# A change to a kernel

A Trainium2 kernel in raw Bass for eight cores. Each change is traced through the code before it is run; then its result is given, and at the end why.

## The inputs

From the reference program:

~~~python
D_MODEL = 1024
BATCH = 8
SEQ = 2048
DEPTH = 1
DEC_BATCH = 128
DEC_SEQ = 4
PAST_LEN = 16384
PAGE_SIZE = 128
N_META = 16
POOL_WINDOWS = (2, 4, 8, 16)
N_POOL_GROUPS = len(POOL_WINDOWS)
POOL_W = D_MODEL // 2
POOL_GC = POOL_W // N_POOL_GROUPS
POOL_BUF = max(POOL_WINDOWS) - 1
CONV_W = D_MODEL - POOL_W
CONV_HEADS = 4
CONV_K = 3
CONV_BUF = CONV_K - 1
MIX_W = POOL_W + CONV_W
IN_W = POOL_W + 3 * CONV_W
D_FF = 4 * D_MODEL
EPS = 1e-6
kernel_name = "hymba_pool_shortconv_decode_step"
def setup_inputs(seed: int = 0) -> dict:
    key = jax.random.key(seed)
    ks = jax.random.split(key, 16)
    f32 = jnp.float32
    n = lambda k, s, sc: jax.random.normal(k, s, f32) * sc
    return {
        "x_prompt": n(ks[0], (BATCH, SEQ, D_MODEL), 1.0),
        "x_sample": n(ks[1], (DEC_BATCH, DEC_SEQ, D_MODEL), 1.0),
        "state_pool": n(ks[2], (DEPTH, DEC_BATCH, POOL_BUF, POOL_W), 1.0),
        "state_conv": n(ks[3], (DEPTH, DEC_BATCH, CONV_BUF, CONV_W), 1.0),
        "meta_tokens": n(ks[4], (N_META, D_MODEL), 1.0),
        "norm1_g": 1.0 + n(ks[5], (DEPTH, D_MODEL), 0.05),
        "w_in": n(ks[6], (DEPTH, D_MODEL, IN_W), D_MODEL ** -0.5),
        "pool_w": n(ks[7], (DEPTH, N_POOL_GROUPS, POOL_GC, POOL_GC), POOL_GC ** -0.5),
        "pool_scale": 1.0 + n(ks[8], (DEPTH, POOL_W), 0.1),
        "conv_w": n(ks[9], (DEPTH, CONV_K, CONV_W), CONV_K ** -0.5),
        "w_out": n(ks[10], (DEPTH, MIX_W, D_MODEL), MIX_W ** -0.5),
        "norm2_g": 1.0 + n(ks[11], (DEPTH, D_MODEL), 0.05),
        "w1": n(ks[12], (DEPTH, D_MODEL, D_FF), D_MODEL ** -0.5),
        "w2": n(ks[13], (DEPTH, D_FF, D_MODEL), D_FF ** -0.5),
        "final_g": 1.0 + n(ks[14], (D_MODEL,), 0.05),
    }
~~~

## The kernel

This version passes the check below. Parts that the changes do not touch are left out, as marked.

~~~python
import contextlib
import numpy as np
import concourse.bass as bass
import concourse.mybir as mybir
from concourse.bass_utils import run_bass_kernel_spmd
F32 = mybir.dt.float32
BF16 = mybir.dt.bfloat16
U8 = mybir.dt.uint8
ALU = mybir.AluOpType
AF = mybir.ActivationFunctionType
N_CORES = 8
D = 1024
# ... lines 13 to 18 left out
POOL_WIN = (2, 4, 8, 16)
PROMPT_COLS = (448, 464, 464, 448, 224)
NG = len(PROMPT_COLS)
LAST = NG - 1
SKIP = tuple(NMETA if g == 0 else 0 for g in range(NG))
CSKIP = tuple(NMETA - 2 if g == 0 else 0 for g in range(NG))
# ... lines 25 to 27 left out
NB = max(N_IN)
H = 16
UL = H + max(PROMPT_COLS)
NBLK = 4
NSTEP = NBLK * NG
# ... lines 33 to 37 left out
class Engine:
    def __init__(self, queue):
        self.queue = queue
        self.passed = {}
    def wait_ge(self, sem, count):
        if count > self.passed.get(id(sem), 0):
            self.queue.wait_ge(sem, count)
            self.passed[id(sem)] = count
def build_nc():
    nc = bass.Bass("TRN2", target_bir_lowering=False)
    def din(name, shape):
        return nc.dram_tensor(name, list(shape), F32, kind="ExternalInput").ap()
    def dout(name, shape):
        return nc.dram_tensor(name, list(shape), F32, kind="ExternalOutput").ap()
# ... lines 52 to 95 left out
    ONES = carve(128 * 2, BF16)
# ... lines 97 to 138 left out
    A2 = [carve(8 * NB * 2, BF16, "p (c n) -> p c n", c=8, at=o) for o in A2_OFF]
    MD1_OFF = MD_OFF + 8 * NB * 2
    WS1 = [{j: wtile(R2 + (3 * u + q) * 2048) for q, j in enumerate((1, 2, 4))} for u in range(2)]
    SPLIT = [carve(2 * 256 * 2, BF16, "p (k f) -> p k f", k=2, at=o) for o in (R2 + 16384, MD1_OFF + 6144)]
    WS2 = [{1: wtile(R2 + 12288), 2: wtile(R2 + 14336), 4: wtile(MD1_OFF)}, {1: wtile(MD1_OFF + 2048), 2: wtile(MD1_OFF + 4096)}]
    assert R2 + 16384 + 1024 <= A2_OFF[0] and MD1_OFF + 6144 + 1024 <= CV_OFF
    HALF = 4 * (NB // 2) * 2
    ASUM_OFF, XSUM_OFF, RT_OFF = CV_OFF, CV_OFF + 3 * HALF, CV_OFF + 6 * HALF
    RT = [carve(NB * 4, F32, at=RT_OFF + j * NB * 4) for j in range(4)]
    assert RT_OFF + 4 * NB * 4 <= cur[0]
    RB = [carve(2 * NB * 4, F32, "p (t n) -> p t n", t=2, at=MD1_OFF + i * 2 * NB * 4) for i in range(2)]
    S3L = [[wtile(R0 + (2 * layer + u) * 2048) for u in range(2)] for layer in range(2)]
    RBL = [carve(2 * NB * 4, F32, "p (t n) -> p t n", t=2, at=R0 + 8192 + i * 2 * NB * 4) for i in range(2)]
    SQL = [carve(2 * NB * 4, F32, "p (t n) -> p t n", t=2, at=H2_OFF[0] + i * 2 * NB * 4) for i in range(2)]
    ACCL = carve(2 * NB * 4, F32, "p (t n) -> p t n", t=2, at=H2_OFF[1])
    HIL, LOL = (carve(NB * 2, BF16, at=H2_OFF[1] + 2 * NB * 4 + i * NB * 2) for i in range(2))
    RSL = carve(NB * 4, F32, at=H2_OFF[1] + 2 * NB * 4 + 2 * NB * 2)
    assert 4 * NB * 4 <= 8 * N_IN[0] * 2 and 4 * NB * 4 <= 8 * N_IN[1] * 2
    HIN, LON = (carve(NB * 2, BF16, at=R0 + 8192 + i * NB * 2) for i in range(2))
    RSN = carve(NB * 4, F32, at=R0 + 8192 + 2 * NB * 2)
    def squares(v):
        n = M_OUT[v % 5]
        at = [H2_OFF[0], H2_OFF[0] + 2 * NB * 4, H2_OFF[1], H2_OFF[1] + 2 * NB * 4]
        if v == 11:
            at = [H2_OFF[2], at[2], H2_OFF[2] + 2 * NB * 4, at[3]]
        return [carve(2 * n * 4, F32, "p (t n) -> p t n", t=2, at=o) for o in at]
    TSQ = carve(2 * M_OUT[LAST] * 4, F32, "p (t n) -> p t n", t=2, at=RT_OFF)
    OUT = [carve(8 * TM * 4, F32, "p (k n) -> p k n", k=8, at=H2_OFF[2 + i]) for i in range(2)]
    WIN0K = WIN[0].rearrange("p c k e -> p (c k e)").rearrange("p (k c e) -> p k c e", k=8, c=4)
    SQ4 = (SQ[0], SQ[1], ACC, CV0)
    psall = nc.alloc_psum_tensor("psall", [128, 4096], F32).ap()
    PSP = [psall[:, i * 1024:(i + 1) * 1024].rearrange("p (t n) -> p t n", t=2) for i in range(4)]
    def ubuf(g):
        return U1 if g == 1 else UB
    def cvbuf(g, p):
        return CVL[:, 2 * p:2 * p + 2, :] if g == LAST else (CV0, CV1)[p]
    def xcols(g, k0, k1):
        return X[g][:, k0:k1, SKIP[g]:]
    def xhalves(g):
        h = M_OUT[g] // 2
        return [[H2[g][:, 4 * k:4 * k + 4, SKIP[g] + c * h:SKIP[g] + (c + 1) * h] for c in range(2)] for k in range(2)]
    def ahalves(i):
        h = M_OUT[i % NG] // 2
        return [[A2[i % 2][:, 4 * k:4 * k + 4, c * h:(c + 1) * h] for c in range(2)] for k in range(2)]
    def sums_at(off, g):
        h = M_OUT[g] // 2
        return [carve(4 * h * 2, BF16, "p (k n) -> p k n", k=4, at=off + j * 4 * h * 2) for j in range(4 if g == LAST else 3)]
    def xsums(i):
        t = sums_at(XSUM_OFF, i % NG)
        return {1: t[0], 2: t[1], 4: t[2], 3: t[3] if i % NG == LAST else xhalves(i % NG)[0][1]}
    def asums(i):
        t = sums_at(ASUM_OFF, i % NG)
        return {1: t[0], 2: t[1], 4: t[2], 3: ahalves(i)[0][1]}
    def w1q(b, u):
        return [[W1H[b % 2][h][:, 4 * k:4 * k + 4, 256 * u:256 * u + 256] for k in range(2)] for h in range(2)]
    def w2q(u):
        return [[W2B[:, 2 * h + u, 4 * k:4 * k + 4, :] for k in range(2)] for h in range(2)]
    def w1s(b, u, j):
        return [WS1[u][j] if j != 3 else w1q(b, u)[1][0] if b < NBLK - 1 else S3L[0][u]]
    def w2s(b, u, j):
        if j == 3:
            return [w2q(u)[1][0] if b < NBLK - 1 else S3L[1][u]]
        return SPLIT if (u, j) == (1, 4) else [WS2[u][j]]
    def rows(pieces, k):
        return pieces[0][:, k, :] if len(pieces) == 1 else pieces[k // 2][:, k % 2, :]
    def stats(v):
        if v in (10, 11):
            return squares(v)[1:], squares(v)[0], HIN, LON, RSN
        return (SQ, ACC, HI, LO, RS) if v < 10 else (SQL, ACCL, HIL, LOL, RSL)
    def square_at(v, j):
        sq, acc, hi, lo, rs = stats(v)
        return acc if j == 0 else sq[j - 1] if v in (10, 11) else sq[j % 2]
    def four(kind, i):
        return [(kind, i, p) for p in range(4)]
    def two(kind, g):
        return [(kind, g, p) for p in range(2)]
    ROUND = (two("u", 0) + two("u", 1) + two("c", 0) + two("h", 0) + [("c", 1, 0), ("b", 0, 0), ("c", 1, 1), ("b", 0, 1)] + two("h", 1) + four("o", 0)
             + two("b", 1) + four("o", 1) + two("u", 2) + two("c", 2) + two("h", 2) + two("b", 2) + two("u", 3) + two("c", 3) + two("h", 3) + two("b", 3)
             + four("o", 2) + two("u", 4) + two("c", 4) + two("h", 4) + four("o", 3) + two("b", 4) + four("f", 0) + four("o", 4) + four("f", 1))
    DORDER = {i: (0, 1, 2, 3) if i == 18 else (0, 2, 1, 3) for i in DOWN8}
    for i in range(NSTEP - 3):
        ROUND += [("D", i, u) for u in range(2)] if i in DOWN7 else [("d", i, p) for p in DORDER[i]]
        ROUND += [("U", i + 2, u) for u in range(2)]
# ... lines 222 to 228 stand in the diff
            lo, hi = (3 * p + 2, 3 * p) if uses // 2 % 2 == 0 else (3 * p, 3 * p + 2)
            uses += 1
# ... lines 231 to 237 stand in the diff
                BEFORE[unit + (first,)] = [held[q]] if q in held else []
                held[q] = unit + (first,)
            continue
        if kind == "d":
            q = DPLACE[g][DORDER[g].index(p)]
        elif kind == "f" and g in FPLACE:
            q = FPLACE[g][p]
        else:
            q, turn = turn % 3, turn + 1
        PLACE[unit] = q
        BEFORE[unit] = list(dict.fromkeys(held[j] for j in (2 * q, 2 * q + 1) if j in held))
        held[2 * q] = held[2 * q + 1] = unit
        reach[2 * q] = reach[2 * q + 1] = (TM if (kind, g) in (("f", NSTEP - 1), ("f", NSTEP)) else M_OUT[g % NG] if kind in "odf"
                                           else N_IN[g] - {"u": 0, "c": CSKIP[g], "h": CSKIP[g], "b": SKIP[g]}[kind])
    def pair(kind, g, p):
        return PLACE[kind, g, p]
    def bank(kind, i, u, first):
        return psall[:, 512 * BANKS[kind, i, u][first]:512 * BANKS[kind, i, u][first] + M_OUT[i % NG]]
    def ups(i):
        return 2 * sum(j < i for j in UP7)
    def downs(i):
        return 2 * sum(j < i for j in DOWN7)
    def plain(i):
        return 4 * sum(j < i for j in DOWN8)
    def relus(i):
        return 4 * (i - ups(i) // 2)
    def firsts(i):
        return 4 * (i - ups(i) // 2)
    def norm_src(v, k0, k1):
        return X[v][:, k0:k1, :] if v < 5 else xcols(v % 5, k0, k1)
    def norm_n(v):
        return N_IN[v] if v < 5 else M_OUT[v % 5]
    def norm_dst(v, k):
        g = v % 5
        return H2[g][:, k:k + 1, :] if v < 5 else H2[g][:, k:k + 1, SKIP[g]:] if v < 10 else xcols(g, k, k + 1)
    def norm_gain(v):
        return (g1T, g2T, fgT)[v // 5]
    def chain(v):
        return 5 * (v - 2)
    def taps(g):
        return 4 * min(g, 2) + 3 * max(g - 2, 0)
    def tail_pair(p):
        return PSP[(p + 1) % 2]
    def tail_squares(half, p):
        return (TSQ if p == 0 else SQL[p % 2])[:, :, half * TM:half * TM + TM]
    SQUARE_V = (0, 5, 76, 80)
    with contextlib.ExitStack() as st:
        def sem(name):
            return st.enter_context(nc.semaphore(name))
        cst_in, pwf_in, sp_in, sc_in = sem("cst_in"), sem("pwf_in"), sem("sp_in"), sem("sc_in")
        x_in = [[sem("x%d_%d_in" % (g, j)) for j in range(4)] if g < 2 else sem("x%d_in" % g) for g in range(NG)]
        win0_in = [sem("win0_%d_in" % j) for j in range(4)]
        win_in = [None] + [[sem("win%d_%d_in" % (q, c)) for c in range(4)] for q in range(1, 4)]
        wout_in = [sem("wout%d_in" % j) for j in range(2)]
        w1_in = [[sem("w1_%d_%d_in" % (i, h)) for h in range(2)] for i in range(2)]
        w2_in = [sem("w2_%d_in" % p) for p in range(4)]
        npp_out, nps_out, ncp_out, ncs_out, y_out = sem("npp_out"), sem("nps_out"), sem("ncp_out"), sem("ncs_out"), sem("y_out")
        ones_set, ones32_set, zero_set, psc_set = sem("ones_set"), sem("ones32_set"), sem("zero_set"), sem("psc_set")
        gained_v, gained_a, first_sq, first_sum = sem("gained_v"), sem("gained_a"), sem("first_sq"), sem("first_sum")
        cast_v, cast_a = sem("cast_v"), sem("cast_a")
        u_full, c_full, h_full, b_full, o_full = sem("u_full"), sem("c_full"), sem("h_full"), sem("b_full"), sem("o_full")
        f_full, d_full, t_full, stat_full, fold_full = sem("f_full"), sem("d_full"), sem("t_full"), sem("stat_full"), sem("fold_full")
        u_out_v, u_out_a, us_out, c_out_v, c_out_a, cs_out = sem("u_out_v"), sem("u_out_a"), sem("us_out"), sem("c_out_v"), sem("c_out_a"), sem("cs_out")
        u_taken = sem("u_taken")
        z_done, y_done, x_mixed, relu_done, x_added = sem("z_done"), sem("y_done"), sem("x_mixed"), sem("relu_done"), sem("x_added")
        squared_v, squared_a = sem("squared_v"), sem("squared_a")
        up_full, up_last_full, down_full, down_last_full = sem("up_full"), sem("up_last_full"), sem("down_full"), sem("down_last_full")
        down_added, down_last_added, taken, made = sem("down_added"), sem("down_last_added"), sem("taken"), sem("made")
        seeded = sem("seeded")
        rectified, raised = sem("rectified"), sem("raised")
        w1_sum, w1_diff, w2_sum, w2_diff = sem("w1_sum"), sem("w1_diff"), sem("w2_sum"), sem("w2_diff")
        x_sum, x_diff, a_sum = sem("x_sum"), sem("x_diff"), sem("a_sum")
        u_halo, scan0_done, scan_done, ws_kept, pool0_done, pool_done, spool = (sem("u_halo"), sem("scan0_done"), sem("scan_done"), sem("ws_kept"),
                                                                                 sem("pool0_done"), sem("pool_done"), sem("spool"))
        tap = [sem("tap%d" % c) for c in range(4)]
        stap = [sem("stap%d" % c) for c in range(4)]
        z_halo = [sem("z_halo%d" % c) for c in range(4)]
        pws_set, wout_folded = sem("pws_set"), sem("wout_folded")
        sq_done, sum_chain, hi_done, ln_done, rs_done, applied = sem("sq_done"), sem("sum_chain"), sem("hi_done"), sem("ln_done"), sem("rs_done"), sem("applied")
        t_added, t_sq, t_sum, t_gain_a, t_gain_p, t_ln, t_rs, t_scaled = (sem("t_added"), sem("t_sq"), sem("t_sum"), sem("t_gain_a"), sem("t_gain_p"),
# ... lines 318 to 340 left out
        def emptied(kind, g, p, first=0):
            if kind == "U":
                n = ups(g) + p + 1
                return built(n, 12) if first == 5 else lifted(n, 21 if first == 1 else 11)
            if kind == "D":
                return added(downs(g) + p + 1, {1: 4, 5: 3, 2: 2}[first])
            if kind == "u":
                return (u_out_v, p + 1) if g == 0 else (u_taken, p + 1) if g == 1 else (u_out_a, 2 * (g - 2) + p + 1) if g < LAST else (us_out, p + 1)
            if kind == "c":
                return (c_out_v, 2 * g + p + 1) if g < 2 else (c_out_a, 2 * (g - 2) + p + 1) if g < LAST else (cs_out, p + 1)
            if kind == "h":
                return z_done, 2 * g + p + 1
            if kind == "b":
                return y_done, 2 * g + p + 1
            if kind == "f":
                return relu_done, relus(g) + p + 1
            if kind == "d":
                return x_added, plain(g) + DORDER[g].index(p) + 1
            return x_mixed, 4 * g + p + 1
# ... lines 360 to 422 left out
        def _(queue):
            e = Engine(queue)
            def claim(kind, g, p):
                for before in BEFORE[kind, g, p]:
                    e.wait_ge(*emptied(*before))
                if kind == "d" and g == 5 and PLACE[kind, g, p] == 3:
                    e.wait_ge(applied, 64)
                return PSP[PLACE[kind, g, p]]
            def warm(n):
                for _ in range(n):
                    queue.matmul(out=PSP[2][:, 1, 0:128], lhsT=ONES, rhs=ONES, start=True, stop=True)
# ... lines 434 to 459 left out
            def stat(v):
                n = norm_n(v)
                sq, acc, hi, lo, rs = stats(v)
# ... lines 463 to 465 left out
                else:
                    e.wait_ge(applied, 8 * (v - 4) + 8)
                if v >= 10:
                    e.wait_ge(x_added, plain(16))
                queue.matmul(out=PSP[3][:, v % 2, 0:n], lhsT=ONES, rhs=hi[:, 0:n], start=True, stop=False)
                queue.matmul(out=PSP[3][:, v % 2, 0:n], lhsT=ONES, rhs=lo[:, 0:n], start=False, stop=True).then_inc(stat_full, 1)
            def fold(q):
                e.wait_ge(pws_set, q + 1)
                e.wait_ge(wout_in[0], 16)
                if q == 0:
                    e.wait_ge(rs_done, 4)
                else:
                    e.wait_ge(wout_folded, q)
                for t in range(2):
                    ins = queue.matmul(out=PSP[3][:, t, :], lhsT=PWS[:, q, :], rhs=WOUT[:, q, t * 512:(t + 1) * 512], start=True, stop=True)
                ins.then_inc(fold_full, 1)
            def in_proj(kind, g, p, full, fold_at=None, stat_at=None, sum_at=None):
                q = "uchb".index(kind)
                skip = {"u": 0, "c": CSKIP[g], "h": CSKIP[g], "b": SKIP[g]}[kind]
                n = N_IN[g] - skip
                ps = claim(kind, g, p)
                for t in range(2):
                    c = 2 * p + t
                    if q:
                        e.wait_ge(win_in[q][c], 16)
                    for k in range(8):
                        if stat_at is not None and stat_at[0:2] == (t, k):
                            stat(stat_at[2])
                        if sum_at == (t, k):
                            second_stat()
                        if g >= 2:
                            e.wait_ge(applied, 8 * (g - 2) + k + 1)
                        ins = queue.matmul(out=ps[:, t, 0:n], lhsT=WIN0K[:, k, c, :] if q == 0 else WIN[q][:, c, k, :], rhs=H2[g][:, k, skip:],
                                           start=(k == 0), stop=(k == 7))
                    if t == 0 and fold_at is not None:
                        fold(fold_at)
                ins.then_inc(full, 1)
            def mixed_chunk(g, k):
                if k == 0:
                    e.wait_ge(pool0_done, g + 1)
                    if g == LAST:
                        e.wait_ge(spool, 1)
                elif k < 4:
                    e.wait_ge(pool_done, 3 * g + k)
                    if g == LAST:
                        e.wait_ge(spool, (5, 10, 16)[k - 1])
                else:
                    e.wait_ge(y_done, 2 * g + (k - 4) // 2 + 1)
                if g == 0:
                    if k < 4:
                        e.wait_ge(wout_folded, k + 1)
                    else:
                        e.wait_ge(wout_in[1], 16)
            def out_proj(g, p, stat_at=None):
                n, m = M_OUT[g], MD[g % 2]
                order = (4, 5, 6, 7, 0, 1, 2, 3) if g == 0 else (4, 5, 0, 1, 2, 3, 6, 7)
                ps = claim("o", g, p)
                parts = (order[:6], order[6:]) if p == 0 else (order,)
                for part in parts:
                    for t in range(2):
                        d = 2 * p + t
                        for k in part:
                            if stat_at is not None and stat_at[0:2] == (t, k):
                                stat(stat_at[2])
                            mixed_chunk(g, k)
                            ins = queue.matmul(out=ps[:, t, 0:n], lhsT=WOUT[:, k, d * 128:(d + 1) * 128], rhs=m[:, k, 0:n],
                                               start=(k == order[0]), stop=(k == order[7]))
                ins.then_inc(o_full, 1)
            def up(i, p, stat_at=None):
                b, g = divmod(i, NG)
                n, h = M_OUT[g], p // 2
                ps = claim("f", i, p)
                e.wait_ge(w1_in[b % 2][h], 16 * (b // 2 + 1))
                for t in range(2):
                    f = 2 * (p % 2) + t
                    for k in range(8):
                        if stat_at is not None and stat_at[0:2] == (t, k):
                            stat(stat_at[2])
                        if b == 0:
                            e.wait_ge(applied, 8 * (3 + g) + k + 1)
# ... lines 546 to 563 stand in the diff
                for h in range(2):
# ... lines 565 to 572 stand in the diff
                e.wait_ge(*w1_ready(b, u, 1))
                e.wait_ge(*x_ready(i, 1))
                product("U", i, u, 5, 5, w1s(b, u, 1), xs[1], up_full)
            def up_body(i, u, between=None):
                b, x, n = i // NG, xhalves(i % NG), ups(i) + u
                w, xs = w1q(b, u), xsums(i)
                e.wait_ge(*w1_ready(b, u, 2))
                e.wait_ge(*x_ready(i, 2))
                e.wait_ge(*took(n + 1, 1))
                product("U", i, u, 6, 1, w1s(b, u, 2), xs[2], up_full)
                product("U", i, u, 2, 2, [w[0][1]], x[1][0], up_full)
                if between is not None:
                    between()
                e.wait_ge(*w1_ready(b, u, 4))
                e.wait_ge(*took(n + 1, 5))
                product("U", i, u, 3, 5, w1s(b, u, 4), x[1][1], up_full)
                e.wait_ge(*w1_ready(b, u, 3))
                e.wait_ge(*x_ready(i, 3))
                e.wait_ge(*took(n + 1, 6))
                product("U", i, u, 7, 1, w1s(b, u, 3), xs[3], up_full)
            def up_last(i, u):
                b, n = i // NG, ups(i) + u
                e.wait_ge(*x_ready(i, 4))
                e.wait_ge(*built(n + 1, 22))
                product("U", i, u, 4, 1, [w1q(b, u)[1][1]], xsums(i)[4], up_last_full)
            def down_head(i, u):
                b, x = i // NG, ahalves(i)
                w, xs = w2q(u), asums(i)
                e.wait_ge(w2_in[u], 16 * (b + 1))
                e.wait_ge(w2_in[2 + u], 16 * (b + 1))
                for p in range(4):
# ... lines 604 to 611 stand in the diff
                e.wait_ge(*w2_ready(b, u, 1))
                e.wait_ge(*a_ready(i, 1))
                product("D", i, u, 5, 5, w2s(b, u, 1), xs[1], down_full)
            def down_body(i, u):
                b, x, n = i // NG, ahalves(i), downs(i) + u
                w, xs = w2q(u), asums(i)
                e.wait_ge(*w2_ready(b, u, 2))
                e.wait_ge(*a_ready(i, 2))
                e.wait_ge(seeded, n + 1)
                product("D", i, u, 6, 1, w2s(b, u, 2), xs[2], down_full)
                product("D", i, u, 2, 2, [w[0][1]], x[1][0], down_full)
                e.wait_ge(*w2_ready(b, u, 4))
                e.wait_ge(*added(n + 1, 5))
                product("D", i, u, 3, 5, w2s(b, u, 4), x[1][1], down_full)
                e.wait_ge(*w2_ready(b, u, 3))
                e.wait_ge(*a_ready(i, 3))
                e.wait_ge(*added(n + 1, 6))
                product("D", i, u, 7, 1, w2s(b, u, 3), xs[3], down_full)
            def down_last(i, u):
                n = downs(i) + u
                e.wait_ge(*a_ready(i, 4))
                e.wait_ge(*added(n + 1, 7))
                product("D", i, u, 4, 1, [w2q(u)[1][1]], asums(i)[4], down_last_full)
            def down(i, p, last=None):
                b, g = divmod(i, NG)
                n = M_OUT[g]
                ps = claim("d", i, p)
                e.wait_ge(w2_in[p], 16 * (b + 1))
# ... lines 640 to 645 stand in the diff
                        last()
                ins.then_inc(d_full, 1)
            def tail_up(half, p):
                lo, h = half * TM, p // 2
                ps = claim("f", NSTEP - 1 + half, p)
                for t in range(2):
                    f = 2 * (p % 2) + t
                    for k in range(8):
                        ins = queue.matmul(out=ps[:, t, 0:TM], lhsT=W1H[1][h][:, k, f * 128:(f + 1) * 128], rhs=H2[LAST][:, k, lo:lo + TM],
                                           start=(k == 0), stop=(k == 7))
                ins.then_inc(f_full, 1)
            def tail_down(half, p, part=None):
                i = 4 * half + p
                if i < 2:
                    e.wait_ge(relu_done, relus(NSTEP) + (2, 4)[i])
                else:
                    e.wait_ge(t_added, i - 1)
                for t in range(2):
                    for f in range(8):
                        hidden(e, NSTEP - 1 + half, f // 2)
                        if part is not None and (t, f) == part:
                            tail_stat(0)
                        ins = queue.matmul(out=tail_pair(p)[:, t, 0:TM], lhsT=W2B[:, p, f, t * 128:(t + 1) * 128], rhs=A2[1][:, f, half * TM:half * TM + TM],
                                           start=(f == 0), stop=(f == 7))
                ins.then_inc(t_full, 1)
            def tail_stat(half):
                out = PSP[2][:, half, 0:TM]
                e.wait_ge(t_sum, (3, 4)[half])
                parts = (0, 2, 3) if half else (0,)
                for p in parts:
                    if p:
                        e.wait_ge(t_sq, 4 * half + p + 1)
                    for t in range(2):
                        ins = queue.matmul(out=out, lhsT=ONES32, rhs=tail_squares(half, p)[:, t, :], start=(p + t == 0), stop=(p == parts[-1] and t == 1))
                ins.then_inc(stat_full, 1)
            e.wait_ge(ones_set, 1)
            warm(90)
            e.wait_ge(ones32_set, 1)
            for j in range(4):
                first_stat(j)
                if j < 3:
                    warm(8)
            for j in range(4):
                u_step(0, j)
            for j in range(4):
                u_step(1, j)
            in_proj("c", 0, 0, c_full)
            in_proj("c", 0, 1, c_full, sum_at=(0, 4))
            for p in range(2):
                in_proj("h", 0, p, h_full)
            in_proj("c", 1, 0, c_full)
            in_proj("b", 0, 0, b_full)
            in_proj("c", 1, 1, c_full)
            in_proj("b", 0, 1, b_full)
            in_proj("h", 1, 0, h_full, fold_at=0)
            fold(1)
            in_proj("h", 1, 1, h_full, fold_at=2)
            fold(3)
            for p in range(4):
                out_proj(0, p)
            for p in range(2):
                in_proj("b", 1, p, b_full)
            out_proj(1, 0, stat_at=(0, 1, 2))
            out_proj(1, 1)
            out_proj(1, 2)
            out_proj(1, 3, stat_at=(1, 4, 3))
            in_proj("u", 2, 0, u_full)
            in_proj("u", 2, 1, u_full, stat_at=(1, 4, 4))
            for kind, full in (("c", c_full), ("h", h_full), ("b", b_full)):
                for p in range(2):
                    in_proj(kind, 2, p, full)
            for p in range(2):
                in_proj("u", 3, p, u_full)
            for p in range(2):
                in_proj("c", 3, p, c_full)
            in_proj("h", 3, 0, h_full)
            in_proj("h", 3, 1, h_full, stat_at=(0, 3, 5))
            for p in range(2):
                in_proj("b", 3, p, b_full)
            for p in range(4):
                out_proj(2, p)
            for p in range(2):
                in_proj("u", 4, p, u_full)
            in_proj("c", 4, 0, c_full, stat_at=(0, 5, 6))
            in_proj("c", 4, 1, c_full)
# ... lines 731 to 795 left out
        def add_squares(e, queue, v, j):
            n = norm_n(v)
            sq, acc, hi, lo, rs = stats(v)
# ... lines 799 to 805 left out
        def fold_sum(e, queue, v):
            n = norm_n(v)
            sq, acc, hi, lo, rs = stats(v)
            e.wait_ge(sum_chain, chain(v) + 3)
            queue.tensor_tensor(out=acc[:, 0, 0:n], in0=acc[:, 0, 0:n], in1=acc[:, 1, 0:n], op=ALU.add).then_inc(sum_chain, 1)
        def low_part(e, queue, v):
            n = norm_n(v)
            sq, acc, hi, lo, rs = stats(v)
            e.wait_ge(hi_done, v - 1)
            e.wait_ge(stat_full, v)
            queue.tensor_tensor(out=lo[:, 0:n], in0=acc[:, 0, 0:n], in1=hi[:, 0:n], op=ALU.subtract).then_inc(sum_chain, 1)
# ... lines 817 to 833 left out
        def spool_add(e, queue, c, level):
            L, Hh, step = 304, 240, 16 << level
            lo = Hh - (POOL_WIN[c] - 2) * 16 + 16 * sum(2 << i for i in range(level))
# ... lines 837 to 842 left out
            queue.tensor_tensor(out=PT[level % 2][:, lo:L], in0=src[:, lo:L], in1=src[:, lo - step:L - step], op=ALU.add).then_inc(spool, 1)
# ... lines 844 to 848 left out
        def free_a2(e, i, p):
# ... lines 850 to 859 left out
            else:
                before = min(i, NSTEP - 1) - 2
                if before in DOWN7:
                    e.wait_ge(down_last_full, downs(before + 1))
                else:
                    e.wait_ge(d_full, plain(before + 1))
# ... lines 866 to 868 left out
        def _(queue):
# ... lines 870 to 893 left out
            def scaled_out(g, p, dst, lo, hi, off, power, done):
                kind = "u" if done is u_out_v else "c"
                r = RSD[g][power - 1][:, lo:hi]
                e.wait_ge(rs_done, 2 * g + power)
                queue.tensor_tensor(out=dst, in0=PSP[pair(kind, g, p)][:, :, lo - off:hi - off], in1=r.unsqueeze(1).to_broadcast([128, 2, hi - lo]),
# ... lines 899 to 916 left out
            def z_out(g, p):
                c0, lo, n = 2 * p, (0 if g == 0 else H) + CSKIP[g], PROMPT_COLS[g] + SKIP[g] - CSKIP[g]
                ps = PSP[pair("h", g, p)]
                z = ZB[:, c0:c0 + 2, lo:lo + n]
# ... lines 921 to 1102 left out
            def make(i, u, q):
# ... lines 1104 to 1108 left out
                queue.tensor_tensor(out=t, in0=bank("U", i, u, first), in1=t, op=ALU.add).then_inc(made, 1)
            def add_down(i, u, j):
# ... lines 1111 to 1116 left out
                queue.tensor_tensor(out=x, in0=bank("D", i, u, first).rearrange("p (t n) -> p t n", t=2), in1=x, op=ALU.add).then_inc(down_last_added if j == 4 else down_added, 1)
            def square(i, p, m, lo, n):
# ... lines 1119 to 1121 left out
                queue.tensor_tensor(out=A2[m][:, 2 * p:2 * p + 2, lo:lo + n], in0=r, in1=r, op=ALU.mult).then_inc(squared_v, 1)
# ... lines 1123 to 1134 left out
            queue.memset(ONES, 1.0 / D).then_inc(ones_set, 1)
            queue.memset(ONES32, 1.0 / D).then_inc(ones32_set, 1)
# ... lines 1137 to 1532 left out
        def _(queue):
# ... lines 1534 to 1584 left out
            def high(v):
# ... lines 1586 to 1588 left out
                sq, acc, hi, lo, rs = stats(v)
                queue.copy(out=hi[:, 0:n], in_=acc[:, 0, 0:n]).then_inc(hi_done, 1)
# ... lines 1591 to 1666 left out
            def square(i, p, m, lo, n):
                e.wait_ge(relu_done, relus(i) + p + 1)
                free_a2(e, i, p)
                queue.activation(out=A2[m][:, 2 * p:2 * p + 2, lo:lo + n], in_=rbuf(i, p)[:, :, 0:n], func=AF.Square).then_inc(squared_a, 1)
# ... lines 1671 to 1676 left out
            def take(i, u, j):
                n, m = ups(i) + u, M_OUT[i % NG]
                e.wait_ge(*upped(n + 1, j))
                if j == 1:
                    for before in BEFORE["U", i, u, 2]:
                        e.wait_ge(*emptied(*before))
                    out = bank("U", i, u, 2)
# ... lines 1684 to 1690 left out
                queue.copy(out=out, in_=bank("U", i, u, 5 if j == 5 else 1)).then_inc(taken, 1)
            def seed(i, u):
                e.wait_ge(*downed(downs(i) + u + 1, 1))
                for before in BEFORE["D", i, u, 2]:
                    e.wait_ge(*emptied(*before))
                queue.copy(out=bank("D", i, u, 2), in_=bank("D", i, u, 1)).then_inc(seeded, 1)
            def lifted_from(i, u, q):
                return bank("U", i, u, 1 if q == 21 else 2) if q in (21, 11) else kept(u, {12: 6, 22: 5}[q])[:, 0:M_OUT[i % NG]]
# ... lines 1699 to 1707 left out
            def raise_(i, u, q):
# ... lines 1709 to 1713 left out
                out = A2[i % 2][:, 4 * f + 2 * u:4 * f + 2 * u + 2, c * h:(c + 1) * h]
# ... lines 1715 to 2074 left out
def kernel(x_prompt, x_sample, state_pool, state_conv, meta_tokens, norm1_g, w_in, pool_w, pool_scale, conv_w,
# ... lines 2076 to 2093 left out
    for c in range(N_CORES):
        m = dict(shared)
        sl = slice(c * NSEQ_S, (c + 1) * NSEQ_S)
        xs = x_sample[sl].transpose(1, 0, 2).reshape(NS, D)
# ... lines 2098 to 2111 left out
    y_prompt = np.empty((N_CORES, SEQ, D), np.float32)
    y_sample = np.empty((N_CORES * NSEQ_S, TS, D), np.float32)
# ... lines 2114 to 2117 left out
    for c in range(N_CORES):
# ... lines 2119 to 2122 left out
        y_sample[sl] = y[SEQ:].reshape(TS, NSEQ_S, D).transpose(1, 0, 2)
# ... lines 2124 to 2128 left out
~~~

## The check

Each version is built for the chip and then run in the instruction-level simulator with its race detector on. The run must end, and the outputs must be finite and agree with the reference within bounds. A version can fail by a data race, a semaphore race, a deadlock, NaN or inf, wrong values, a read of memory that it has not written, or a refusal by the build. The simulator fills memory that was never written with NaN and refuses most reads of bytes that still belong to an earlier tile. The race detector takes semaphore waits and drains, with what follows from them, as order. Queue order serves between TensorE's matmuls and transposes, except in the row-tile case below; on another engine it does not order a compute instruction's write after an earlier compute instruction's read, whatever the distance. It also counts as data races, when nothing orders them, two engines on one PSUM bank and 32-partition quadrant, reads included; two matmuls from different row tiles of one tiling mode into one bank and quadrant; and two Pool instructions in which different Q7 cores both read or both write the same 16 partitions, the cores being counted from each operand's start partition. A wait on an engine's compute instruction covers its earlier compute instructions. Most reads of SBUF or PSUM bytes last written under another tensor's name are refused, padding included.

## Change 1, to the kernel above

~~~diff
--- before.py
+++ after.py
@@ -222,7 +222,7 @@
     ROUND += [("D", 17, u) for u in range(2)] + four("d", 18) + four("f", NSTEP - 1) + four("f", NSTEP)
     DPLACE = {0: (0, 1, 0, 2), 5: (3, 0, 1, 2), 10: (3, 0, 1, 2), 15: (3, 0, 1, 2), 18: (0, 1, 0, 1)}
     FPLACE = {NSTEP - 1: (2, 0, 1, 2), NSTEP: (0, 1, 2, 0)}
-    PLACE, BANKS, BEFORE, FILL, held, reach, turn, uses = {}, {}, {}, {}, {}, {}, 0, 0
+    PLACE, BANKS, BEFORE, WIDEN, held, reach, turn, uses = {}, {}, {}, {}, {}, {}, 0, 0
     for kind, g, p in ROUND:
         unit = (kind, g, p)
         if kind in "UD":
@@ -231,7 +231,7 @@
             BANKS[unit] = {1: lo, 5: 3 * p + 1, 2: hi}
             m = M_OUT[g % NG]
             if reach[hi] < m:
-                FILL[unit] = reach[hi], m
+                WIDEN[held[hi]] = WIDEN.get(held[hi], ()) + ((hi, reach[hi], m),)
             reach[lo] = reach[3 * p + 1] = m
             reach[hi] = max(reach[hi], m)
             for first, q in BANKS[unit].items():
@@ -546,18 +546,19 @@
                         ins = queue.matmul(out=ps[:, t, 0:n], lhsT=W1H[b % 2][h][:, k, f * 128:(f + 1) * 128], rhs=H2[g][:, k, SKIP[g]:],
                                            start=(k == 0), stop=(k == 7))
                 ins.then_inc(f_full, 1)
+            def widen(unit, x):
+                for q, lo, hi in WIDEN.get(unit, ()):
+                    half = (hi - lo) // 2
+                    queue.matmul(out=psall[:, 512 * q + lo:512 * q + hi], lhsT=ONES, rhs=x[:, 0:2, 0:half], start=False, stop=True, skip_group_check=True)
             def product(kind, i, u, j, first, w, x, done):
                 h, out = M_OUT[i % NG] // 2, bank(kind, i, u, first)
+                if j == 4:
+                    widen((kind, i, u, 1), x)
                 for t in range(2):
                     for k in range(4):
                         ins = queue.matmul(out=out[:, t * h:(t + 1) * h], lhsT=rows(w, k)[:, t * 128:(t + 1) * 128], rhs=x[:, k, 0:h],
                                            start=(j == first != 2 and t + k == 0), stop=(t == 1 and k == 3), skip_group_check=True)
                 ins.then_inc(done, 1)
-            def fill(kind, i, u, x):
-                for before in BEFORE[kind, i, u, 2]:
-                    e.wait_ge(*emptied(*before))
-                lo, hi = FILL[kind, i, u]
-                queue.matmul(out=bank(kind, i, u, 2)[:, lo:hi], lhsT=ONES, rhs=x[:, 0, 0:hi - lo], start=False, stop=True, skip_group_check=True)
             def up_head(i, u):
                 b, x, n = i // NG, xhalves(i % NG), ups(i) + u
                 w, xs = w1q(b, u), xsums(i)
@@ -565,8 +566,6 @@
                     e.wait_ge(w1_in[b % 2][h], 16 * (b // 2 + 1))
                 for before in BEFORE["U", i, u, 1]:
                     e.wait_ge(*emptied(*before))
-                if ("U", i, u) in FILL:
-                    fill("U", i, u, x[0][0])
                 product("U", i, u, 1, 1, [w[0][0]], x[0][0], up_full)
                 for before in BEFORE["U", i, u, 5]:
                     e.wait_ge(*emptied(*before))
@@ -604,8 +603,6 @@
                     hidden(e, i, p)
                 for before in BEFORE["D", i, u, 1]:
                     e.wait_ge(*emptied(*before))
-                if ("D", i, u) in FILL:
-                    fill("D", i, u, x[0][0])
                 product("D", i, u, 1, 1, [w[0][0]], x[0][0], down_full)
                 for before in BEFORE["D", i, u, 5]:
                     e.wait_ge(*emptied(*before))
@@ -640,6 +637,8 @@
                 for t in range(2):
                     for f in range(8):
                         hidden(e, i, f // 2)
+                        if (t, f) == (1, 7):
+                            widen(("d", i, p), A2[i % 2])
                         ins = queue.matmul(out=ps[:, t, 0:n], lhsT=W2B[:, p, f, t * 128:(t + 1) * 128], rhs=A2[i % 2][:, f, 0:n],
                                            start=(f == 0), stop=(f == 7))
                     if t == 0 and last is not None:
~~~

### Trace

1. The hunks in order:
 - `FILL` becomes `WIDEN`, a build-time table.
 - The ROUND loop now appends `(hi, reach[hi], m)` under `held[hi]`, the bank's previous holder.
 - A helper `widen` is added. It is one matmul with ONES into `psall[:, 512*q+lo:512*q+hi]`, with `start=False`, and its moving operand is `x[:, 0:2, 0:half]`.
 - `product` calls `widen((kind, i, u, 1), x)` when `j == 4`. `fill` and its waits go.
 - `up_head` and `down_head` lose their `fill` calls.
 - `down` calls `widen(("d", i, p), A2[i % 2])` before its matmul at (t, f) = (1, 7).

2. Purpose of the matmul. `take` and `seed` copy a bank into the unit's bank 2 with ScalarE, and `product(..., 2, 2, ...)` then adds onto it with no start (`j == first != 2`). The Trainium skill's PSUM page says ScalarE writes leave the written-bits alone, and that a matmul without `first_mm` adds where the bit is set and overwrites where it is clear. Every column 0..m of bank hi therefore needs its bit set by an earlier matmul after the last start there. `reach` counts those columns.

3. Is `held[hi]` always a key that `widen` is called with? Calls exist for `(kind, i, u, 1)` and `("d", i, p)` only. The widths that fit PROMPT_COLS, with `TM` as half of the last, are M_OUT = 448, 464, 464, 448, 288 (288 = 224 + 64 sample columns). M_OUT's own line is left out. Each U or D pair advances `uses` by 2, so lo and hi swap every pair.
 - U2 comes after d0. DPLACE[0] = (0,1,0,2) over DORDER (0,2,1,3), so p0→0, p2→1, p1→0, p3→2. For u=0, hi=0 is held by ("d",0,1). For u=1, hi=3 is held by ("d",0,2). Both reach 448, giving entries (0,448,464) and (3,448,464). Both keys are served.

4. Middle trips, with A and B the two alternating banks:
 - D1: hi is U2's lo, reach 464. No entry.
 - U3: lo gets 448, and hi reaches 464.
 - D2: hi is U3's lo, 448 < 464. The entry sits under ("U",3,u,1).
 - U4: hi 464. D3: hi is U4's lo, 288 < 448, entry under ("U",4,u,1).
 - U5: hi 448. D4: hi 448 ≥ 288.
 - U6: hi is D4's lo, 288 < 464, entry under ("D",4,u,1).
 The holder of hi is the previous unit's `{1: lo}`, so its tuple ends in 1 each time.

5. The later plain steps. Nine pairs run before U7, so hi = 2 and 5. DPLACE[5] = (3,0,1,2) gives p2→0, p1→1, p3→2, so the holders are ("d",5,1) and ("d",5,3). Before U12 there are eighteen pairs, so hi = 0 and 3, with holders ("d",10,2) and ("d",10,1). U17 repeats the U7 case. Last trip: D17 takes hi from U18's lo, 448 < 464, under ("U",18,u,1). No entry falls under an `f`, an `o` or a `first` of 2 or 5, so none is dropped.

6. Could a start matmul clear the widened bits before they are used? For U and D, the bank's start came at product 1, and product 4 runs on the same bank without a start (`j == first` is 4 == 1, false). The next user is the following unit's bank 2, which never starts. For `d`, the starts are at f=0 of each t, and (1, 7) follows both. With t=0 in bank 2q and t=1 in bank 2q+1, either bank has had its start. The bits survive.

7. Does widening in mid-group spoil data? ("d",0,2) and bank 3: the t=1 group is open on columns 0..448, and `widen` writes 448..464. Columns are disjoint and no start is given, so the last matmul still adds to its own sum. In U4, product 4's columns are 0..288 and `widen` writes 288..448. The written values are finite (ONES times bf16 data), overwriting cleared bits, and are covered by the ScalarE copy before anyone reads them. The `stop=True` changes nothing on the chip by the same PSUM page. `skip_group_check=True` stands on the call; what the group tracking does with the following unskipped `d` matmul is not printed.

8. Operands. The differences are 16, 160 and 176, so half is 8, 80 and 88. For U4 and D4 the x is `t[2]` of the sums, [128, 4, 144], so 0:80 and 0:88 fit; one chunk of 160 or 176 would not. Both operands are bf16, the moving size 176 is below 512, and the end at 464 stays inside the bank. The output is 2-D [128, 176] and the moving operand [128, 2, 88], with equal element counts. The Trainium skill does not say that the dimensions must match one by one; the builder's check is unseen.

9. Are those operand bytes written? In `up_last` the line `e.wait_ge(*x_ready(i, 4))` precedes the product, and in `down_last` `a_ready(i, 4)` does; product 4 reads all four chunks of the same tile. In `down`, `hidden(e, i, f // 2)` has run for 0 to 3 by then, and `widen` reads chunks 0 and 1 of A2. Reuse of those bytes is gated on counters raised by the matmul that follows, so the added read is covered.

10. Bank conflicts with another engine. `widen` touches the very bank product 4 is about to write, after `built(n + 1, 22)` or `added(n + 1, 7)`. It adds no bank that was not already claimed. In `down`, bank 0 of ("d",0,1) has finished its t=0 group, but its reader waits on `d_full`, raised at the last matmul, after `widen`. All PE writes use the full array, so no row tiles are involved.

11. Waits that go with `fill`: `emptied(*before)` for BEFORE[..., 2] on the PE. What follows on that bank?
 - `take` with j == 1 loops over the same BEFORE["U", i, u, 2] before its copy, and `seed` does the same for D.
 - PE then waits `took(n + 1, 1)` or `seeded` before products 6 and 2. Product 6 goes to bank 1; product 2 writes bank hi, after the copy.
 - For the holder (…,1), `emptied` is `lifted(n, 21)` or `added(…, 4)`; for `d` it is `x_added`. Each follows the full counter of a matmul issued after `widen`, so the copy is ordered after the widening write.
 `Engine.passed` records only waits really issued, so a removed wait cannot make a later one vanish. Nor does moving the write earlier create a cycle, as `widen` adds no wait of its own.

12. Weighing. No certain fault is found. The riskiest new access is `widen` in the open t=1 group of a `d` unit (banks 3 and 5); the disjoint columns and `start=False` close it. For the dropped waits, the loop over BEFORE in `take` and `seed` closes the order. Remaining doubt lies in checks on the 3-D moving operand or on the group. The forecast is that the version passes.

Verdict before the run: it passes the check (chance of passing: 80 in 100).

### Result

The version passed the check.

## Why change 1 passed

A near version failed with a data race:

~~~text
PsumBankConflict: PSUM bank conflict (core 0): DVE READ(psall) and the earlier PE WRITE(psall) both use PSUM bank 3, partitions 0-31, and nothing orders them: the earlier instruction is PE instruction #1264 and engine DVE is only synchronized with PE instructions through #1263.
Prior Instruction I-1581 :  PE Matmult out=[dt.float32@psall_set+1984:[[4096, 128], [1, 16]]] in=[dt.bfloat16@big_set+85312:[[106368, 128], [464, 2], [1, 8]], dt.bfloat16@big_set+51200:[[106368, 128], [1, 128]]] start_tensor_calc=False stop_tensor_calc=True tile_size=(128, 128) tile_position=(0, 0) 
[cut]
~~~

From that version to this one:

~~~diff
--- before.py
+++ after.py
@@ -553,4 +553,6 @@
             def product(kind, i, u, j, first, w, x, done):
                 h, out = M_OUT[i % NG] // 2, bank(kind, i, u, first)
+                if j == 4:
+                    widen((kind, i, u, 1), x)
                 for t in range(2):
                     for k in range(4):
@@ -558,6 +560,4 @@
                                            start=(j == first != 2 and t + k == 0), stop=(t == 1 and k == 3), skip_group_check=True)
                 ins.then_inc(done, 1)
-                if j == 4:
-                    widen((kind, i, u, 1), x)
             def up_head(i, u):
                 b, x, n = i // NG, xhalves(i % NG), ups(i) + u
@@ -638,4 +638,6 @@
                     for f in range(8):
                         hidden(e, i, f // 2)
+                        if (t, f) == (1, 7):
+                            widen(("d", i, p), A2[i % 2])
                         ins = queue.matmul(out=ps[:, t, 0:n], lhsT=W2B[:, p, f, t * 128:(t + 1) * 128], rhs=A2[i % 2][:, f, 0:n],
                                            start=(f == 0), stop=(f == 7))
@@ -643,5 +645,4 @@
                         last()
                 ins.then_inc(d_full, 1)
-                widen(("d", i, p), A2[i % 2])
             def tail_up(half, p):
                 lo, h = half * TM, p // 2
~~~

The easiest place to break is the issue point of `widen` against the counter that releases its bank. Its matmul carries no increment, so other engines learn of it only through a later PE instruction. In `product` it precedes the matmuls that end in `ins.then_inc(done, 1)`; in `down` it precedes the (1, 7) matmul, whose `ins.then_inc(d_full, 1)` covers earlier PE instructions.

The near version issued `widen` after both increments. Its message names I-1581: offset 1984 = 3*512 + 448, 16 columns, moving steps [464, 2], [1, 8], which is `A2` layout. That is entry (3, 448, 464), held by ("d", 0, 2). DVE was synchronized through PE #1263, which in the near version's issue order is the matmul carrying `d_full`, while the widening was #1264. DVE's read of bank 3 was therefore unordered with it, although the read columns likely end at 448. The deciding rules are the check's: same bank and quadrant conflict, and a wait covers only earlier instructions. The PSUM page agrees that disjoint columns still collide on trn2. The sibling placement after product 4 is not named in the printed part of the message.

The values also hold: no start on the bank follows `widen` before the ScalarE copy, so product 2 adds to the seed in every column.

The trace in hindsight. Step 10 decided it: the reader waits on `d_full`, "raised at the last matmul, after `widen`", and step 11 extends that to the copies. Recounted: entries for D2, D3 and U6, holders at U7, U12 and U17, differences 16, 160 and 176, halves 8, 80 and 88. Steps 3 and 4 infer the M_OUT widths; the message's column 448 agrees for step 0. Steps 9 to 11 rest partly on left-out helpers and waits (`x_ready`, `a_ready`, `hidden`, the readers). The pass settles step 8's doubt over the 3-D moving operand and step 7's over the group tracking. Step 12 ranks the open group as riskiest, while the near run shows the counter placement to be the sharper edge.

To carry over. When a change adds a matmul without its own increment to a PSUM bank that another engine later reads or writes, check that the matmul carrying the counter that engine waits on is issued after it, even if the columns are disjoint.
